# A change to a kernel

A Trainium2 kernel in Tile. Each change is traced through the code before it is run; then its result is given, and at the end why.

## The inputs

From the reference program:

~~~python
D_MODEL = 1024
BATCH = 1
SEQ = 1024
DEPTH = 2
N_EVEN = (DEPTH + 1) // 2
N_ODD = DEPTH // 2
HGRN_DIM = D_MODEL // 2
HGRN_HEAD_DIM = 128
HGRN_HEADS = HGRN_DIM // HGRN_HEAD_DIM
HGRN_CHUNK = 64
S5_DIM = D_MODEL - HGRN_DIM
S5_GROUP = 16
S5_GROUPS = S5_DIM // S5_GROUP
S5_STATE = 64
S5_DT_MIN = 1e-3
S5_DT_MAX = 1e-1
EVEN_IN = 4 * HGRN_DIM + S5_DIM
MLA_HEADS = 8
MLA_Q_RANK = 384
MLA_KV_RANK = 256
MLA_NOPE = 128
MLA_ROPE = 64
MLA_V = 128
MLA_QK = MLA_NOPE + MLA_ROPE
ODD_IN = MLA_Q_RANK + MLA_KV_RANK + MLA_ROPE
ROPE_THETA = 10000.0
Q_BLOCK = 128
D_FF = 2816
CONV_W = 3
EPS = 1e-6
kernel_name = "hybrid_hgrn2_s5_mla_convffn"
~~~

The reference program's inputs, by name, type and shape:

~~~text
x: float32 [1, 1024, 1024]
positions: int32 [1, 1024]
norm_mix_g: float32 [2, 1024]
norm_ffn_g: float32 [2, 1024]
final_norm_g: float32 [1024]
even_w_in: float32 [1, 1024, 2560]
hgrn_lb_logits: float32 [2, 512]
hgrn_norm_g: float32 [1, 512]
s5_a_re: float32 [1, 32, 64]
s5_a_im: float32 [1, 32, 64]
s5_log_dt: float32 [1, 32]
s5_b_re: float32 [1, 32, 64, 16]
s5_b_im: float32 [1, 32, 64, 16]
s5_c_re: float32 [1, 32, 16, 64]
s5_c_im: float32 [1, 32, 16, 64]
s5_d: float32 [1, 512]
s5_w_glu: float32 [1, 512, 512]
s5_b_glu: float32 [1, 512]
even_w_out: float32 [1, 1024, 1024]
odd_w_in: float32 [1, 1024, 704]
mla_q_norm_g: float32 [1, 384]
mla_w_uq: float32 [1, 384, 1536]
mla_kv_norm_g: float32 [1, 256]
mla_w_ukv: float32 [1, 256, 2048]
odd_w_out: float32 [1, 1024, 1024]
ffn_w_in: float32 [2, 1024, 5632]
ffn_conv_w: float32 [2, 3, 2816]
ffn_conv_b: float32 [2, 2816]
ffn_w_out: float32 [2, 2816, 1024]
~~~

## The kernel

This version passes the check below. Parts that the changes do not touch are left out, as marked.

~~~python
import math
from contextlib import ExitStack, contextmanager
import numpy as np
import concourse.bacc as bacc
import concourse.bass as bass
import concourse.tile as tile
from concourse import mybir
from concourse.bass_utils import run_bass_kernel_spmd
from concourse.masks import make_identity
F32 = mybir.dt.float32
F32R = mybir.dt.float32r
BF16 = mybir.dt.bfloat16
# ... lines 13 to 16 left out
P = 128
D = 1024
S = 1024
HALF = 512
KD = D // P
TB = HALF // P
FF = 2816
NF = FF // P
EPS = 1e-6
HG = 512
HEADS = 4
S5C = 8
NCH = S // S5C
GROUPS, STATE, GH = 32, 64, 16
GB = 4
# ... lines 32 to 37 stand in the diff
ROUND = 12582912.0
class Trunk:
    def __init__(self, ctx, tc, a, out):
        self.ctx, self.tc, self.nc, self.a, self.out = ctx, tc, tc.nc, a, out
        pool = lambda **k: ctx.enter_context(tc.tile_pool(reuse_waits="tile", **k))
        self.const = pool(name="const", bufs=1)
        self.big = pool(name="big", bufs=7)
# ... lines 45 to 53 stand in the diff
        with self.tc.tile_pool(name="ps", bufs=1, space=bass.MemoryType.PSUM, reuse_waits="tile") as self.ps:
            self.banks = banks
            yield
    def slot(self, tag, shape, dtype=F32, name="slot"):
        bufs = {"h": 2, "hn": 2, "g": 3}[tag]
        return self.big.tile(shape, dtype, tag=tag, name=name, bufs=bufs)
    def bank(self, name="bank", tag="mm"):
        return self.ps.tile([P, HALF], F32, tag=tag, name=name, bufs=self.banks[tag])
    def constants(self):
        nc, c = self.nc, self.const
        self.ident = c.tile([P, P], F32, name="ident")
        make_identity(nc, self.ident)
        self.ident16 = c.tile([P, P], BF16, name="ident16")
        nc.vector.tensor_copy(self.ident16, self.ident)
        mask = c.tile([P, P], F32, name="mask")
        nc.gpsimd.memset(mask, 0.0)
# ... lines 70 to 74 left out
    def split(self, hi, lo, src, scale=None):
        nc = self.nc
        if scale is None:
            nc.scalar.activation(hi, src, AF.Copy)
            nc.vector.tensor_tensor(out=lo, in0=src, in1=hi.bitcast(F32), op=ALU.subtract)
        else:
            if isinstance(scale, float):
                nc.scalar.activation(hi, src, AF.Copy, scale=scale)
            else:
                nc.scalar.activation(hi, src, AF.Identity, scale=scale)
            nc.vector.scalar_tensor_tensor(
                out=lo, in0=src, scalar=scale, in1=hi.bitcast(F32), op0=ALU.mult, op1=ALU.subtract
            )
    def weight(self, src):
        nc = self.nc
        if len(src.shape) == 4:
            _, k, h, c = src.shape
            n = h * c
            view = lambda t: t[:, : k * n].rearrange("p (k h c) -> p k h c", k=k, h=h)
# ... lines 94 to 102 stand in the diff
        else:
            nc.sync.dma_start(out=view(raw), in_=src)
        self.split(hi[:, : k * n], lo[:, : k * n], raw[:, : k * n])
        v = lambda t: t[:, : k * n].rearrange("p (k n) -> p k n", k=k)
        return v(hi), v(lo)
    def mm3(self, out, l, r, start, stop):
        mm = self.nc.tensor.matmul
        mm(out, l[0], r[0], start=start, stop=False)
        mm(out, l[0], r[1], start=False, stop=False)
        mm(out, l[1], r[0], start=False, stop=stop)
    def rstd(self, ss, n, width, tag="v"):
        nc, sm = self.nc, self.small
        v = sm.tile([P, 16], F32, tag=tag, name="v")[:, :width]
        i = sm.tile([P, 16], I32, tag=tag + "i", name="vi")[:, :width]
        y = sm.tile([P, 16], F32, tag=tag + "y", name="vy")[:, :width]
        t = sm.tile([P, 16], F32, tag=tag + "t", name="vt")[:, :width]
        nc.vector.tensor_scalar(out=v, in0=ss, scalar1=1.0 / n, scalar2=EPS, op0=ALU.mult, op1=ALU.add)
        nc.vector.tensor_scalar(
            out=i, in0=v.bitcast(I32), scalar1=1, scalar2=None, op0=ALU.logical_shift_right
        )
        nc.vector.tensor_scalar(
            out=y.bitcast(I32), in0=i, scalar1=-1, scalar2=0x5F375A86, op0=ALU.mult, op1=ALU.add
        )
        for _ in range(3):
            nc.vector.tensor_tensor(out=t, in0=y, in1=y, op=ALU.mult)
            nc.vector.scalar_tensor_tensor(out=t, in0=t, scalar=-0.5, in1=v, op0=ALU.mult, op1=ALU.mult)
            nc.vector.scalar_tensor_tensor(out=y, in0=t, scalar=1.5, in1=y, op0=ALU.add, op1=ALU.mult)
        return y
    def gain(self, row):
        t = self.w.tile([P, D], F32, tag="gain", name="gain", bufs=1)
        self.nc.sync.dma_start(out=t, in_=row.to_broadcast([P, D]))
        return t
    def norm_rows(self, h, g, batch=4, tags=("hn", "hn")):
        nc = self.nc
        hi = self.slot(tags[0], [P, KD, HALF], F32R, name="hn_hi")
        lo = self.slot(tags[1], [P, KD, HALF], F32R, name="hn_lo")
        ss = self.small.tile([P, TB], F32, tag="ss", name="ss")
        for b0 in range(0, TB, batch):
            xs = []
            for t in range(b0, b0 + batch):
                junk = self.small.tile([P, D], F32, tag="xn", name="junk")
                nc.scalar.activation(junk, h[:, t], AF.Square, accum_out=ss[:, t:t + 1])
            r = self.rstd(ss[:, b0:b0 + batch], D, batch)
            for t in range(b0, b0 + batch):
                xn = self.small.tile([P, D], F32, tag="xn", name="xn")
# ... lines 148 to 150 left out
                for q in range(2):
                    ps = self.bank(name="tps", tag="t")
                    for k in range(4):
                        nc.tensor.transpose(
                            ps[:, k * P:(k + 1) * P], xn[:, (4 * q + k) * P:(4 * q + k + 1) * P], self.ident
                        )
                    dst = lambda x: x[:, 4 * q:4 * q + 4, t * P:(t + 1) * P]
# ... lines 158 to 160 left out
        V = self.nc.vector
# ... lines 162 to 165 left out
        V.tensor_scalar(out=r, in0=x, scalar1=-88.0, scalar2=88.7, op0=ALU.max, op1=ALU.min)
        V.tensor_scalar(out=k, in0=r, scalar1=1.0 / math.log(2.0), scalar2=ROUND, op0=ALU.mult, op1=ALU.add)
        V.tensor_scalar(out=k, in0=k, scalar1=ROUND, scalar2=None, op0=ALU.subtract)
# ... lines 169 to 171 left out
        V.tensor_scalar(out=dst, in0=r, scalar1=1.0 / 5040.0, scalar2=None, op0=ALU.mult)
        for c in (1 / 720.0, 1 / 120.0, 1 / 24.0, 1 / 6.0, 0.5, 1.0):
            V.scalar_tensor_tensor(out=dst, in0=dst, scalar=c, in1=r, op0=ALU.add, op1=ALU.mult)
        V.tensor_scalar(out=k, in0=k, scalar1=127.0, scalar2=8388608.0, op0=ALU.add, op1=ALU.mult)
        V.tensor_copy(i, k)
        V.scalar_tensor_tensor(out=dst, in0=dst, scalar=1.0, in1=i.bitcast(F32), op0=ALU.add, op1=ALU.mult)
    def cmul(self, outr, outi, ar, ai, br, bi, t):
        V = self.nc.vector
        V.tensor_tensor(out=outr, in0=ar, in1=br, op=ALU.mult)
        V.tensor_tensor(out=t, in0=ai, in1=bi, op=ALU.mult)
        V.tensor_tensor(out=outr, in0=outr, in1=t, op=ALU.subtract)
        V.tensor_tensor(out=outi, in0=ar, in1=bi, op=ALU.mult)
        V.tensor_tensor(out=t, in0=ai, in1=br, op=ALU.mult)
        V.tensor_tensor(out=outi, in0=outi, in1=t, op=ALU.add)
    def turn_rows(self, src, rows, cols, name):
        ps = self.bank(name=name, tag="t")
        self.nc.tensor.transpose(ps[:cols, :rows], src, self.ident[:rows, :rows])
        return ps[:cols, :rows]
    def s5_setup(self, sp, setup_pool):
        nc, a = self.nc, self.a
        V = nc.vector
        G, H = GROUPS, GH
        st = {}
# ... lines 195 to 203 left out
        st.update(turn=turn, quarter=quarter)
        with setup_pool() as tp:
            tmp = lambda shape, name: tp.tile(shape, F32, name=name, bufs=1)
            cols = {}
            for name in ("a_re", "a_im"):
                rows = tmp([G, P], name + "_rows")
# ... lines 210 to 216 left out
            dt, mag, ang, n, sin, cos, t = (tmp([P, G], x) for x in ("dt", "mag", "ang5", "n5", "sin5", "cos5", "t5"))
# ... lines 218 to 238 left out
            for k in (1, 2, 4):
                lo, hi = slice(1, k + 1), slice(k + 1, 2 * k + 1)
# ... lines 241 to 266 left out
            wide = [P, G, H]
# ... lines 268 to 276 left out
            for dst, order, sc in ((z1, ("c_re", "c_im"), neg), (z2, ("c_im", "c_re"), -1.0)):
                rows = tp.tile([P, 4, P], F32, tag="crows", name="crows", bufs=1)
# ... lines 279 to 300 left out
    def s5_block(self, sp, st, b, u_dram, z_dram, zT):
        nc = self.nc
        V = nc.vector
        gs = slice(GB * b, GB * (b + 1))
        L = S5C
# ... lines 306 to 308 left out
        m, half = b // 2, b % 2
# ... lines 310 to 316 left out
        def power(n, z1, z2, p1, p2, name):
            wide = [P, GB, n, GH]
# ... lines 319 to 328 left out
        ps = self.bank(name="abps", tag="s5")
# ... lines 330 to 350 left out
        V.tensor_tensor(out=ks[:, :, :GH], in0=ks[:, :, :GH], in1=dd, op=ALU.add)
# ... lines 352 to 362 left out
        V.tensor_scalar(out=n, in0=f, scalar1=ROUND, scalar2=ROUND, op0=ALU.add, op1=ALU.subtract)
        V.tensor_tensor(out=f, in0=f, in1=n, op=ALU.subtract)
        sinE = t_(shape3, "sinE")
        nc.scalar.activation(sinE, f, AF.Sin, scale=st["turn"])
# ... lines 367 to 369 left out
        lps = self.bank(name="lsps", tag="s5")
# ... lines 371 to 380 left out
        V.tensor_tensor(out=loc, in0=loc, in1=cosE, op=ALU.mult)
        V.tensor_tensor(out=locs, in0=locs, in1=sinE, op=ALU.mult)
        V.tensor_tensor(out=loc, in0=loc, in1=locs, op=ALU.add)
# ... lines 384 to 390 left out
        V.tensor_tensor(out=w, in0=w, in1=cosE, op=ALU.mult)
        V.tensor_tensor(out=ws, in0=ws, in1=sinE, op=ALU.mult)
        s = t_(shape3, "s")
        V.memset(s[:, :, 0], 0.0)
        V.tensor_tensor(out=s[:, :, 1:], in0=w[:, :, :NCH - 1], in1=ws[:, :, :NCH - 1], op=ALU.subtract)
# ... lines 396 to 402 left out
        V.tensor_scalar(out=q, in0=q, scalar1=0.044715, scalar2=1.0, op0=ALU.mult, op1=ALU.add)
        V.tensor_tensor(out=q, in0=q, in1=y, op=ALU.mult)
        nc.scalar.activation(q, q, AF.Tanh, scale=math.sqrt(2 / math.pi))
        V.scalar_tensor_tensor(out=z, in0=q, scalar=1.0, in1=y, op0=ALU.add, op1=ALU.mult)
# ... lines 407 to 415 left out
        V = nc.vector
        t_ = lambda name: hp.tile([P, HALF], F32, tag="hm", name=name, bufs=6)
        f = t_("f")
        nc.scalar.activation(f, fps, AF.Tanh, scale=0.5)
# ... lines 420 to 422 left out
        V.tensor_scalar(out=kd, in0=f, scalar1=-1.0, scalar2=1.0, op0=ALU.mult, op1=ALU.add)
        V.tensor_copy(d1[:, ::64], f[:, ::64])
        V.memset(f[:, ::64], 0.0)
        V.tensor_tensor_scan(out=e1, data0=f, data1=d1, initial=0.0, op0=ALU.mult, op1=ALU.add)
# ... lines 427 to 429 left out
        V.tensor_tensor(out=kd, in0=kd, in1=inv, op=ALU.mult)
    def hgrn_head(self, hp, hd, kd, qd, el, v, state, first):
        nc = self.nc
        V = nc.vector
# ... lines 434 to 440 left out
        V.tensor_tensor(out=fk[:, 0::2], in0=el[:, 0::2], in1=el[:, 1::2], op=ALU.mult)
# ... lines 442 to 444 left out
        wide = [P, 8, 64]
        V.tensor_tensor(out=c8(qp), in0=c8(qd), in1=fq.unsqueeze(2).to_broadcast(wide), op=ALU.mult)
        V.tensor_tensor(out=c8(k2), in0=c8(kd), in1=fk.unsqueeze(2).to_broadcast(wide), op=ALU.mult)
        aps, tps = self.bank(name="attps", tag="t"), self.bank(name="k2ps", tag="t")
        mm = nc.tensor.matmul
# ... lines 450 to 455 left out
        att, kn = t_("att"), t_("kn2")
# ... lines 457 to 465 left out
        st = t_("st")
        ops = self.bank(name="ohps", tag="t")
# ... lines 468 to 483 left out
        V = nc.vector
        ss = hp.tile([P, TB * HEADS], F32, tag="hss", name="hss")
# ... lines 486 to 491 left out
        V.tensor_tensor(out=v, in0=v, in1=g, op=ALU.mult)
        vv = v.rearrange("p n (h d) -> p (n h) d", d=P)
        V.tensor_tensor(out=vv, in0=vv, in1=r.unsqueeze(2).to_broadcast([P, TB * HEADS, P]), op=ALU.mult)
        for hd in range(HEADS):
# ... lines 496 to 515 left out
        acc = [self.bank(name="tt") for _ in range(TB)]
        for k0 in range(0, KD, 2):
# ... lines 518 to 527 left out
    def even(self, x, hp, s5_pool, y_pool):
        nc, tc, a = self.nc, self.tc, self.a
        V = nc.vector
        w = a["even_w_in"][0]
        g_row = self.gain(a["norm_mix_g"][0:1])
        with tc.high_priority():
            hn = [self.norm_rows(x[0], g_row, batch=1)]
# ... lines 535 to 538 left out
        for m0 in range(0, 4, 2):
            for half in range(2):
                cs = slice(half * 64, half * 64 + 64)
# ... lines 542 to 552 left out
        V.tensor_tensor(out=mx[:, 0], in0=lg[:, 0], in1=lg[:, 1], op=ALU.max)
        V.tensor_tensor(out=lg, in0=lg, in1=mx.to_broadcast([P, 2, HEADS]), op=ALU.subtract)
        self.exp(e, lg, hp, "le")
        V.tensor_tensor(out=lbA, in0=e[:, 0], in1=e[:, 1], op=ALU.add)
        V.reciprocal(lbA, lbA)
        V.tensor_tensor(out=lbB, in0=e[:, 0], in1=lbA, op=ALU.mult)
        V.tensor_scalar(out=lbA, in0=lbB, scalar1=-0.5, scalar2=0.5, op0=ALU.mult, op1=ALU.add)
        V.tensor_tensor(out=lbB, in0=lbB, in1=lbA, op=ALU.add)
# ... lines 561 to 564 left out
        with s5_pool("s5") as tables:
            st = self.s5_setup(tables, lambda: s5_pool("s5_setup"))
            with s5_pool("s5_work") as sp:
# ... lines 568 to 574 left out
                def project(half, step):
# ... lines 576 to 583 left out
                    for h0 in range(0, HEADS, 2):
                        def gates(m, ps):
                            hd = h0 + m
                            el[half, hd] = hp.tile([P, 8], F32, tag="el", name="el", bufs=8)
# ... lines 588 to 613 left out
        with y_pool() as yp:
# ... lines 615 to 622 left out
            for half in range(2):
                hb = self.load_rows(half)
                tiles = [(y[half][:, 0, k], y[half][:, 1, k]) for y in (yb, ya) for k in range(4)]
                rows = a["even_w_out"][0]
# ... lines 627 to 629 left out
    def glu(self, yp, zT):
# ... lines 631 to 634 left out
        for half in range(2):
# ... lines 636 to 642 left out
            for m0 in range(0, 4, 2):
                wt = self.weight(a["s5_w_glu"][0][:, m0 * P:(m0 + 2) * P].rearrange("(k p) n -> p k n", p=P))
# ... lines 645 to 656 left out
    def ffn(self, L, h, pool, after=None):
        nc, tc = self.nc, self.tc
        w_in, w_out = self.a["ffn_w_in"][L], self.a["ffn_w_out"][L]
        taps = self.columns(pool, [self.a["ffn_conv_w"][L][i] for i in range(3)] + [self.a["ffn_conv_b"][L]], NF)
        g_row = self.gain(self.a["norm_ffn_g"][L:L + 1])
        carry = pool.tile([P, NF, 2], F32, name="carry", bufs=1)
        for half in range(2):
            with tc.high_priority():
                hn = self.norm_rows(h[half], g_row)
            for f0, f1 in ((0, 12), (12, NF)):
                g = []
                for f in range(f0, f1, 2):
# ... lines 669 to 671 left out
                    for base in (0, FF):
                        c0 = base + f * P
                        pair = [self.bank(name="au") for _ in range(2)]
                        for kc in range(2):
                            wt = self.weight(
# ... lines 677 to 690 left out
                    for m in range(2):
# ... lines 692 to 694 left out
                        self.split(gt[:, i, 0], gt[:, i, 1], gf)
                        g.append((gt[:, i, 0], gt[:, i, 1]))
                last = after is not None and f1 == NF
                self.project_rows(h[half], g, w_out[f0 * P:f1 * P], after=after if last else None, half=half)
    def conv_gate(self, pool, a, taps, carry, f, half):
# ... lines 700 to 705 left out
        nc.scalar.activation(ax[:, 2:], a, AF.Copy)
# ... lines 707 to 709 left out
        col = lambda i: taps[:, i, f:f + 1]
        nc.vector.tensor_scalar(out=t, in0=ax[:, 2:], scalar1=col(2), scalar2=col(3), op0=ALU.mult, op1=ALU.add)
        for s in (1, 0):
            nc.vector.scalar_tensor_tensor(
                out=t, in0=ax[:, s:s + HALF], scalar=col(s), in1=t, op0=ALU.mult, op1=ALU.add
# ... lines 715 to 726 stand in the diff
                r0 = k0 if not isinstance(w, list) else k0 % 4
                wt = self.weight(rows[r0 * P:(r0 + n) * P, cols].rearrange("(k p) n -> p k n", p=P))
                for t in range(TB):
                    for k in range(n):
                        kk = k0 + k
                        self.mm3(
                            acc[t],
                            [v[:, t * P:(t + 1) * P] for v in x[kk]],
                            [v[:, k] for v in wt],
                            kk == 0, kk == nk - 1,
                        )
            for t in range(TB):
                nc.vector.tensor_tensor(out=h[:, t, cols], in0=h[:, t, cols], in1=acc[t], op=ALU.add)
                if after is not None and col == 1:
                    after(h, half, t)
    def columns(self, pool, rows, n, name="cols"):
        nc = self.nc
        r = len(rows) * n
        assert r <= P
        t = self.small.tile([P, P], F32, tag="rows", name="rows")
        for i, row in enumerate(rows):
            nc.sync.dma_start(out=t[i * n:(i + 1) * n], in_=row.rearrange("(n p) -> n p", p=P))
        ps = self.bank(name="colps", tag="t")
        nc.tensor.transpose(ps[:, :r], t[:r], self.ident[:r, :r])
        c = pool.tile([P, len(rows), n], F32, name=name, bufs=1)
        nc.vector.tensor_copy(c, ps[:, :r].rearrange("p (i n) -> p i n", n=n))
        return c
    def rope_tables(self, pool):
# ... lines 755 to 763 left out
        ps = self.bank(name="posps")
# ... lines 765 to 767 left out
        wide = [P, nb, nf]
        ang, n = (pool.tile(wide, F32, name=x, bufs=1) for x in ("ang", "turns"))
        sin, cos = (pool.tile(wide, F32, name=x, bufs=1) for x in ("sin", "cos"))
        nc.vector.tensor_tensor(
            out=ang, in0=fr.unsqueeze(1).to_broadcast(wide), in1=pos.unsqueeze(2).to_broadcast(wide), op=ALU.mult
        )
        self.reduce(ang, n)
        self.trig(sin, cos, ang, n)
        return cos, sin
    def reduce(self, ang, n):
        V = self.nc.vector
        V.tensor_scalar(out=n, in0=ang, scalar1=1.0 / (2 * math.pi), scalar2=ROUND, op0=ALU.mult, op1=ALU.add)
        V.tensor_scalar(out=n, in0=n, scalar1=ROUND, scalar2=None, op0=ALU.subtract)
        for c in (TWO_PI_HI, TWO_PI_MID, TWO_PI_LO):
            V.scalar_tensor_tensor(out=ang, in0=n, scalar=-c, in1=ang, op0=ALU.mult, op1=ALU.add)
        lim = 3.1415925
        V.tensor_scalar(out=ang, in0=ang, scalar1=lim, scalar2=-lim, op0=ALU.min, op1=ALU.max)
    def trig(self, sin, cos, ang, n):
        nc = self.nc
        V = nc.vector
        nc.scalar.activation(sin, ang, AF.Sin)
        V.scalar_tensor_tensor(out=n, in0=ang, scalar=-1.0, in1=ang, op0=ALU.mult, op1=ALU.max)
        V.tensor_scalar(out=ang, in0=n, scalar1=-1.0, scalar2=math.pi / 2, op0=ALU.mult, op1=ALU.add)
        nc.scalar.activation(cos, ang, AF.Sin)
    def rotate(self, pool, dst, src, cos, sin):
        V = self.nc.vector
        n = dst.shape[1]
        x, y = src[:, :, : ROPE // 2], src[:, :, ROPE // 2:]
        t = pool.tile([P, 8, ROPE // 2], F32, tag="rot", name="rot")[:, :n]
        for o, u, v, op in ((dst[:, :, : ROPE // 2], cos, sin, ALU.subtract), (dst[:, :, ROPE // 2:], sin, cos, ALU.add)):
            V.tensor_tensor(out=o, in0=x, in1=u, op=ALU.mult)
            V.tensor_tensor(out=t, in0=y, in1=v, op=ALU.mult)
            V.tensor_tensor(out=o, in0=o, in1=t, op=op)
    def mla(self, h, keep, pool):
        nc, tc, a = self.nc, self.tc, self.a
# ... lines 803 to 816 stand in the diff
                    tags = ("hn", "hn") if half == 0 else ("h", "g")
                    hn.append(self.norm_rows(h[half], g_row, tags=tags))
                    nc.sync.dma_start(out=spill[half], in_=h[half])
# ... lines 820 to 882 stand in the diff
                    ps.rearrange("p (h c) -> p h c", h=MH),
# ... lines 884 to 895 stand in the diff
                        for k in range(2):
                            tt = t0 + t
                            self.mm3(
                                ps[:, t * 256:(t + 1) * 256],
                                [ck[:, i, k, tt * P:(tt + 1) * P] for i in range(2)],
# ... lines 901 to 941 stand in the diff
            ps = self.bank(name="knps")
            for k in range(2):
# ... lines 944 to 966 stand in the diff
                n = min(HALF, -(-kmax // 256) * 256 - c * HALF)
# ... lines 968 to 978 stand in the diff
                sc.append((ps, min(kmax, (c + 1) * HALF) - c * HALF))
            mx = sm.tile([P, 3], F32, tag="mx", name="mx", bufs=4)
            sv = sm.tile([P, 4], F32, tag="sv", name="sv", bufs=4)
            for c, (ps, n) in enumerate(sc):
                nc.vector.tensor_reduce(out=mx[:, c:c + 1], in_=ps[:, :n], axis=AX.X, op=ALU.max, negate=nch == 1)
# ... lines 984 to 989 left out
            for c, (ps, n) in enumerate(sc):
                nc.scalar.activation(
                    p[:, c * HALF:c * HALF + n], ps[:, :n], AF.Exp, bias=nm, accum_out=sv[:, c:c + 1]
                )
            tot = sv[:, 0:1]
            if nch == 2:
                tot = sv[:, 2:3]
                nc.vector.tensor_tensor(out=tot, in0=sv[:, 0:1], in1=sv[:, 1:2], op=ALU.add)
            nc.vector.reciprocal(out=sv[:, 3:4], in_=tot)
            nc.vector.tensor_scalar(
# ... lines 1000 to 1012 stand in the diff
                    if q is None:
                        off = P
                        nc.gpsimd.memset(hi[:, :P].bitcast(F32), 0.0)
                        nc.gpsimd.memset(lo[:, :P].bitcast(F32), 0.0)
                        continue
                    w = 256 * u + P * v
                    nc.tensor.transpose(ps[:, w:w + P], pb[q][:, kk * P:(kk + 1) * P], self.ident)
            self.split(hi[:, off:], lo[:, off:], ps[:, off:])
            for u, (kk, _) in enumerate(order[j:j + 2]):
                self.mm3(
                    ops[:, :256],
                    [vt[:, x, kk, e * VD:(e + 1) * VD] for x in range(2)],
                    [x[:, 256 * u:256 * u + 256] for x in (hi, lo)],
# ... lines 1026 to 1031 stand in the diff
    def final(self, g_row, pool):
        nc = self.nc
        def after(h, half, t):
            ss = pool.tile([P, 1], F32, tag="fss", name="fss")
            o = pool.tile([P, D], F32, tag="fo", name="o")
            nc.scalar.activation(o, h[:, t], AF.Square, accum_out=ss)
            r = self.rstd(ss, D, 1, "f")
            nc.vector.scalar_tensor_tensor(
                out=o, in0=h[:, t], scalar=r, in1=g_row, op0=ALU.mult, op1=ALU.mult
            )
            t0 = half * HALF + t * P
            nc.sync.dma_start(out=self.out[t0:t0 + P], in_=o)
        return after
    def load_rows(self, half):
        h = self.slot("h", [P, TB, D], name="h")
        for t in range(TB):
            t0 = half * HALF + t * P
            self.nc.sync.dma_start(out=h[:, t], in_=self.a["x"][0, t0:t0 + P])
        return h
def trunk(tc, a, out, parts=("mix0", "ffn0", "mix1", "ffn1")):
    with ExitStack() as ctx:
        T = Trunk(ctx, tc, a, out)
        pool = lambda n: tc.tile_pool(name=n, bufs=2, reuse_waits="tile")
        h = [T.load_rows(i) for i in range(2)]
        for part in parts:
            if part == "mix0":
# ... lines 1058 to 1064 stand in the diff
                with T.weights(5), T.psum(mm=6, t=2), pool(part) as fp:
                    last = None
                    if part == parts[-1]:
                        fin = fp.tile([P, D], F32, name="final_g", bufs=1)
                        tc.nc.sync.dma_start(
                            out=fin, in_=a["final_norm_g"].rearrange("(o d) -> o d", o=1).to_broadcast([P, D])
                        )
                        last = T.final(fin, fp)
                    T.ffn(L, h, fp, after=last)
INS = [
    "x", "positions", "norm_mix_g", "norm_ffn_g", "final_norm_g", "even_w_in", "hgrn_lb_logits",
    "hgrn_norm_g", "s5_a_re", "s5_a_im", "s5_log_dt", "s5_b_re", "s5_b_im", "s5_c_re", "s5_c_im",
    "s5_d", "s5_w_glu", "s5_b_glu", "even_w_out", "odd_w_in", "mla_q_norm_g", "mla_w_uq",
    "mla_kv_norm_g", "mla_w_ukv", "odd_w_out", "ffn_w_in", "ffn_conv_w", "ffn_conv_b", "ffn_w_out",
]
def build(shapes, **kw):
    nc = bacc.Bacc("TRN2", target_bir_lowering=False, num_devices=1, dynamic_dma_scratch_size=1024)
    a = {
        n: nc.dram_tensor(f"in_{n}", list(shapes[n]), I32 if n == "positions" else F32, kind="ExternalInput").ap()
        for n in INS
    }
    out = nc.dram_tensor("trunk_out", [S, D], F32, kind="ExternalOutput").ap()
# ... lines 1087 to 1094 left out
~~~

## The check

Each version is built for the chip and then run in the instruction-level simulator with its race detector on. The run must end, and the outputs must be finite and agree with the reference within bounds. A version can fail by a data race, a semaphore race, a deadlock, NaN or inf, wrong values, a read of memory that it has not written, or a refusal by the build. The simulator fills memory that was never written with NaN and refuses most reads of bytes that still belong to an earlier tile. Tile gives a tile its slot at its first write; tiles of one tag take their slots in the order in which the code first writes them, while other ready work may be reordered; a deadlock over slots is found when the kernel is built.

## Change 1, to the kernel above

~~~diff
--- before.py
+++ after.py
@@ -32,6 +32,8 @@
 QR, KVR, ROPE, NOPE, VD, MH = 384, 256, 64, 128, 128, 8
 QK = NOPE + ROPE
 ORDER = (0, 1, 2, 3)
+AHEAD = 2
+ROPE_LAG = 2
 TWO_PI_HI = 6.28125
 TWO_PI_MID = float(np.float32(2 * math.pi - TWO_PI_HI))
 TWO_PI_LO = float(np.float32(2 * math.pi - TWO_PI_HI - TWO_PI_MID))
@@ -45,9 +47,9 @@
         self.small = pool(name="small", bufs=2)
         self.constants()
     @contextmanager
-    def weights(self, bufs):
+    def weights(self, bufs, size=1024):
         with self.tc.tile_pool(name="w", bufs=2, reuse_waits="tile") as self.w:
-            self.wb = bufs
+            self.wb, self.wsize = bufs, size
             yield
     @contextmanager
     def psum(self, **banks):
@@ -94,9 +96,9 @@
         else:
             _, k, n = src.shape
             view = lambda t: t[:, : k * n].rearrange("p (k n) -> p k n", k=k)
-        raw = self.w.tile([P, 1024], F32, tag="raw", name="raw", bufs=2 if self.wb < 5 else 3)
-        hi = self.w.tile([P, 1024], F32R, tag="whi", name="whi", bufs=self.wb)
-        lo = self.w.tile([P, 1024], F32R, tag="wlo", name="wlo", bufs=self.wb)
+        raw = self.w.tile([P, self.wsize], F32, tag="raw", name="raw", bufs=2 if self.wb < 5 else 3)
+        hi = self.w.tile([P, self.wsize], F32R, tag="whi", name="whi", bufs=self.wb)
+        lo = self.w.tile([P, self.wsize], F32R, tag="wlo", name="wlo", bufs=self.wb)
         if len(src.shape) == 4:
             for i in range(k):
                 nc.sync.dma_start(out=view(raw)[:, i], in_=src[:, i])
@@ -715,12 +717,12 @@
             )
         nc.scalar.activation(t, t, AF.Silu)
         return t
-    def project_rows(self, h, x, w, after=None, half=0):
+    def project_rows(self, h, x, w, after=None, half=0, tags=("mm",) * TB):
         nc = self.nc
         nk = len(x)
         for col in range(2):
             cols = slice(col * HALF, (col + 1) * HALF)
-            acc = [self.bank(name="row") for _ in range(TB)]
+            acc = [self.bank(name="row", tag=tag) for tag in tags]
             for k0 in range(0, nk, 2):
                 n = min(2, nk - k0)
                 rows = w if not isinstance(w, list) else w[k0 // 4]
@@ -803,14 +805,16 @@
         NT = S // P
         w_in = a["odd_w_in"][0]
         w_uq, w_ukv = a["mla_w_uq"][0], a["mla_w_ukv"][0]
-        g_row = self.gain(a["norm_mix_g"][1:2])
         spill = [tc.dram_tile([P, TB, D], F32, name=f"h_spill{i}") for i in range(2)]
-        with self.psum(mm=6, t=2), pool("mla_in") as tp:
-            qg = self.columns(tp, [a["mla_q_norm_g"][0]], QR // P, "qg")
-            kg = self.columns(tp, [a["mla_kv_norm_g"][0]], KVR // P, "kg")
+        ka = keep.tile([P, S], F32R, name="ka", bufs=1)
+        kb = keep.tile([P, S], F32R, name="kb", bufs=1)
+        with self.weights(8, 768), self.psum(mm=6, t=2), pool("mla_in") as tp:
+            g_row = self.gain(a["norm_mix_g"][1:2])
+            gains = {}
+            for name, n in (("q", QR), ("kv", KVR)):
+                gains[name] = tp.tile([P, n], F32, name=name + "_gain", bufs=1)
+                nc.sync.dma_start(out=gains[name], in_=a[f"mla_{name}_norm_g"].to_broadcast([P, n]))
             cos, sin = self.rope_tables(tp)
-            ka = keep.tile([P, S], F32R, name="ka", bufs=1)
-            kb = keep.tile([P, S], F32R, name="kb", bufs=1)
             hn = []
             for half in range(2):
                 with tc.high_priority():
@@ -820,63 +824,23 @@
             cq = [self.slot("g", [P, QR // P, S], F32R, name=n) for n in ("cq_hi", "cq_lo")]
             ck = self.slot("h", [P, 2, KVR // P, S], F32R, name="ckv")
             qr = self.slot("h", [P, NT, MH * ROPE], F32, name="qr")
-            for half in range(2):
-                span = slice(half * HALF, (half + 1) * HALF)
-                for c0, n, r, gain in ((0, QR, QR, qg), (QR, KVR + ROPE, KVR, kg)):
-                    acc = [self.bank(name="low") for _ in range(TB)]
-                    for k0 in range(0, KD, 2):
-                        wt = self.weight(w_in[k0 * P:(k0 + 2) * P, c0:c0 + n].rearrange("(k p) n -> p k n", p=P))
-                        for t in range(TB):
-                            for k in range(2):
-                                self.mm3(
-                                    acc[t][:, :n],
-                                    [x[:, k0 + k, t * P:(t + 1) * P] for x in hn[half]],
-                                    [x[:, k] for x in wt],
-                                    k0 + k == 0, k0 + k == KD - 1,
-                                )
-                    ss = tp.tile([P, TB], F32, tag="lss", name="lss")
-                    low = tp.tile([P, TB, QR], F32, tag="low", name="low", bufs=1)
-                    for t in range(TB):
-                        nc.scalar.activation(low[:, t, :r], acc[t][:, :r], AF.Square, accum_out=ss[:, t:t + 1])
-                    rs = self.rstd(ss, r, TB, "l")
-                    if n > r:
-                        kr = tp.tile([P, TB, ROPE], F32, tag="kr", name="kr")
-                    for t in range(TB):
-                        nc.vector.tensor_scalar(
-                            out=low[:, t, :r], in0=acc[t][:, :r], scalar1=rs[:, t:t + 1], scalar2=None, op0=ALU.mult
-                        )
-                        if n > r:
-                            nc.scalar.activation(kr[:, t], acc[t][:, r:n], AF.Copy)
-                    for k in range(r // P):
-                        ps = self.bank(name="lps", tag="t")
-                        for t in range(TB):
-                            nc.tensor.transpose(ps[:, t * P:(t + 1) * P], low[:, t, k * P:(k + 1) * P], self.ident)
-                        if r == QR:
-                            dst = [x[:, k, span] for x in cq]
-                        else:
-                            dst = [ck[:, i, k, span] for i in range(2)]
-                        self.split(dst[0], dst[1], ps, scale=gain[:, 0, k:k + 1])
-                    if n > r:
-                        rr = tp.tile([P, TB, 2 * ROPE], F32, tag="rr", name="rr")
-                        self.rotate(tp, rr[:, :, :ROPE], kr, cos[:, half * TB:(half + 1) * TB], sin[:, half * TB:(half + 1) * TB])
-                        ps = self.bank(name="krps", tag="t")
-                        nc.gpsimd.tensor_copy(rr[:, :, ROPE:], rr[:, :, :ROPE])
-                        for t in range(TB):
-                            nc.tensor.transpose(ps[:, t * P:(t + 1) * P], rr[:, t], self.ident)
-                        for lo, x in ((slice(0, ROPE), ka), (slice(ROPE, P), kb)):
-                            y = kb if x is ka else ka
-                            nc.scalar.activation(y[lo, span], ps[lo], AF.Copy)
-                            nc.vector.tensor_tensor(
-                                out=x[lo, span], in0=ps[lo], in1=y[lo, span].bitcast(F32), op=ALU.subtract
-                            )
+            parts = (("q", 0, QR, QR, cq), ("kv", QR, KVR + ROPE, KVR, [ck[:, 0], ck[:, 1]]))
+            wts = {
+                name: [
+                    self.weight(w_in[k0 * P:(k0 + 2) * P, c0:c0 + n].rearrange("(k p) n -> p k n", p=P))
+                    for k0 in range(0, KD, 2)
+                ]
+                for name, c0, n, _, _ in parts
+            }
             wr = w_uq.rearrange("(k p) (h c) -> p k h c", p=P, c=QK)[:, :, :, NOPE:]
-            wa, wb = self.weight(wr[:, 0:2]), self.weight(wr[:, 2:3])
-            for t in range(NT):
+            wide = [P, MH, ROPE // 2]
+            rope = []
+            def q_rope(t):
+                if not rope:
+                    rope.extend([x[:, 0] for x in self.weight(wr[:, k:k + 1])] for k in range(3))
                 ps = self.bank(name="qrps")
                 for k in range(3):
-                    wk = [x[:, k] for x in wa] if k < 2 else [x[:, 0] for x in wb]
-                    self.mm3(ps, [x[:, k, t * P:(t + 1) * P] for x in cq], wk, k == 0, k == 2)
-                wide = [P, MH, ROPE // 2]
+                    self.mm3(ps, [x[:, k, t * P:(t + 1) * P] for x in cq], rope[k], k == 0, k == 2)
                 self.rotate(
                     tp,
                     qr[:, t].rearrange("p (h c) -> p h c", h=MH),
@@ -884,12 +848,65 @@
                     cos[:, t].unsqueeze(1).to_broadcast(wide),
                     sin[:, t].unsqueeze(1).to_broadcast(wide),
                 )
-        with self.psum(mm=2, sc=3, t=2, o=1), pool("attn") as at:
+            for t in range(NT):
+                half, tb = t // TB, t % TB
+                cols = slice(t * P, (t + 1) * P)
+                if tb == 0:
+                    kr = tp.tile([P, TB, ROPE], F32, tag="kr", name="kr")
+                ss = tp.tile([P, 2], F32, tag="lss", name="lss")
+                acc = []
+                for j, (name, c0, n, r, dst) in enumerate(parts):
+                    ps = self.bank(name="low")
+                    for k in range(KD):
+                        self.mm3(
+                            ps[:, :n],
+                            [x[:, k, tb * P:(tb + 1) * P] for x in hn[half]],
+                            [x[:, k % 2] for x in wts[name][k // 2]],
+                            k == 0, k == KD - 1,
+                        )
+                    low = tp.tile([P, QR], F32, tag="low", name="low", bufs=4)
+                    nc.scalar.activation(low[:, :r], ps[:, :r], AF.Square, scale=r ** -0.5, accum_out=ss[:, j:j + 1])
+                    acc.append((ps, low))
+                nc.scalar.activation(kr[:, tb], acc[1][0][:, KVR:KVR + ROPE], AF.Copy)
+                rs = self.rstd(ss, 1, 2, "l")
+                for j, (name, c0, n, r, dst) in enumerate(parts):
+                    ps, low = acc[j]
+                    nc.vector.scalar_tensor_tensor(
+                        out=low[:, :r], in0=ps[:, :r], scalar=rs[:, j:j + 1], in1=gains[name], op0=ALU.mult, op1=ALU.mult
+                    )
+                    ps = self.bank(name="lps", tag="t")
+                    for k in range(r // P):
+                        nc.tensor.transpose(ps[:, k * P:(k + 1) * P], low[:, k * P:(k + 1) * P], self.ident)
+                    self.split(dst[0][:, :, cols], dst[1][:, :, cols], ps[:, :r].rearrange("p (k n) -> p k n", n=P))
+                if tb == TB - 1:
+                    span = slice(half * HALF, (half + 1) * HALF)
+                    rr = tp.tile([P, TB, 2 * ROPE], F32, tag="rr", name="rr")
+                    self.rotate(tp, rr[:, :, :ROPE], kr, cos[:, half * TB:(half + 1) * TB], sin[:, half * TB:(half + 1) * TB])
+                    ps = self.bank(name="krps", tag="t")
+                    nc.gpsimd.tensor_copy(rr[:, :, ROPE:], rr[:, :, :ROPE])
+                    for u in range(TB):
+                        nc.tensor.transpose(ps[:, u * P:(u + 1) * P], rr[:, u], self.ident)
+                    for lo, x in ((slice(0, ROPE), ka), (slice(ROPE, P), kb)):
+                        y = kb if x is ka else ka
+                        nc.scalar.activation(y[lo, span], ps[lo], AF.Copy)
+                        nc.vector.tensor_tensor(
+                            out=x[lo, span], in0=ps[lo], in1=y[lo, span].bitcast(F32), op=ALU.subtract
+                        )
+                if t >= ROPE_LAG:
+                    q_rope(t - ROPE_LAG)
+            for t in range(NT - ROPE_LAG, NT):
+                q_rope(t)
+        with self.weights(3), self.psum(mm=2, sc=3, t=2, o=1), pool("attn") as at:
             o = [tc.dram_tile([P, MH, HALF], F32, name=f"o_spill{i}") for i in range(2)]
-            for hp in range(MH // 2):
-                wkv = self.weight(w_ukv[:, hp * 512:(hp + 1) * 512].rearrange("(k p) n -> p k n", p=P))
-                vt = self.slot("g", [P, 2, NT, 2 * VD], F32R, name="vt")
-                wv = [x.rearrange("p k (e n) -> p k e n", e=2)[:, :, :, NOPE:] for x in wkv]
+            wkv, heads, vt, scored, last = {}, {}, {}, [], {}
+            def prepare(hd):
+                hp, e = hd // 2, hd % 2
+                if e == 0:
+                    wkv[hp] = self.weight(w_ukv[:, hp * 512:(hp + 1) * 512].rearrange("(k p) n -> p k n", p=P))
+                heads[hd] = self.head(at, hd, e, wkv[hp], w_uq, cq, ck, qr)
+            def values(hp):
+                vt[hp] = self.slot("g", [P, 2, NT, 2 * VD], F32R, name="vt")
+                wv = [x.rearrange("p k (e n) -> p k e n", e=2)[:, :, :, NOPE:] for x in wkv[hp]]
                 for t0 in range(0, NT, 2):
                     ps = self.bank(name="vps")
                     for t in range(2):
@@ -901,41 +918,48 @@
                                 [x[:, k] for x in wv],
                                 k == 0, k == 1,
                             )
-                    self.split(vt[:, 0, t0:t0 + 2], vt[:, 1, t0:t0 + 2], ps.rearrange("p (t n) -> p t n", t=2))
-                qb = [self.slot("hn", [P, 3, S], F32R, name="qb") for _ in range(2)]
-                for half in range(2):
-                    span = slice(half * HALF, (half + 1) * HALF)
-                    ps = self.bank(name="qsps", tag="t")
-                    for t in range(TB):
-                        nc.tensor.transpose(
-                            ps[:, t * P:(t + 1) * P], qr[:, half * TB + t, hp * P:(hp + 1) * P], self.ident
-                        )
-                    for e in range(2):
-                        hi, lo = slice(e * ROPE, (e + 1) * ROPE), slice((1 - e) * ROPE, (2 - e) * ROPE)
-                        st = qb[e][:, 2, span]
-                        self.split(st[hi], st[lo], ps[hi], scale=QK ** -0.5)
-                for e in range(2):
-                    self.head(at, 2 * hp + e, e, wkv, w_uq, cq, ck, qb[e], (ka, kb)[e], (kb, ka)[e], vt, o)
+                    self.split(vt[hp][:, 0, t0:t0 + 2], vt[hp][:, 1, t0:t0 + 2], ps.rearrange("p (t n) -> p t n", t=2))
+            def weigh():
+                hd, i, pb = scored.pop(0)
+                if hd // 2 not in vt:
+                    values(hd // 2)
+                self.mix(at, hd, hd % 2, i, pb, vt[hd // 2], o[i // 2], last.get(i // 2) if hd == MH - 1 else None)
+            for hd in range(MH):
+                prepare(hd)
+                for i in ORDER:
+                    scored.append((hd, i, self.scores(at, hd % 2, i, heads[hd], (ka, kb)[hd % 2], (kb, ka)[hd % 2])))
+                    if len(scored) > AHEAD:
+                        weigh()
+                    if hd == MH - 1 and i == ORDER[0]:
+                        last[0] = self.gather(o[0], MH - 1)
+            while scored:
+                weigh()
             h2 = []
-        with self.psum(mm=6, t=2):
             for half in range(2):
                 hb = self.slot("h", [P, TB, D], name="h")
                 nc.sync.dma_start(out=hb, in_=spill[half])
                 h2.append(hb)
-                hi = self.slot("g", [P, MH, HALF], F32R, name="o_hi")
-                lo = self.slot("g", [P, MH, HALF], F32R, name="o_lo")
-                ob = self.slot("hn", [P, MH, HALF], F32, name="o_rows")
-                nc.sync.dma_start(out=ob, in_=o[half])
-                for k in range(MH):
-                    self.split(hi[:, k], lo[:, k], ob[:, k])
-                self.project_rows(hb, [(hi[:, k], lo[:, k]) for k in range(MH)], a["odd_w_out"][0])
+                hi, lo = last[0] if half == 0 else self.gather(o[1], MH)
+                self.project_rows(
+                    hb, [(hi[:, k], lo[:, k]) for k in range(MH)], a["odd_w_out"][0], tags=("mm", "mm", "sc", "sc")
+                )
         return h2
-    def head(self, at, hd, e, wkv, w_uq, cq, ck, qb, ka, kb, vt, o):
+    def gather(self, o, n):
+        hi = self.slot("g", [P, MH, HALF], F32R, name="o_hi")
+        lo = self.slot("g", [P, MH, HALF], F32R, name="o_lo")
+        rows = self.slot("hn", [P, MH, HALF], F32, name="o_rows")
+        self.nc.sync.dma_start(out=rows[:, :n], in_=o[:, :n])
+        for k in range(n):
+            self.split(hi[:, k], lo[:, k], rows[:, k])
+        return hi, lo
+    def head(self, at, hd, e, wkv, w_uq, cq, ck, qr):
         nc = self.nc
         scale = QK ** -0.5
         wq = self.weight(w_uq[:, hd * QK:hd * QK + NOPE].rearrange("(k p) n -> p k n", p=P))
-        NT = S // P
-        kn, qn, qs = [], [], []
+        qb = self.slot("hn", [P, 3, S], F32R, name="qb")
+        kn = []
+        pair = slice((hd - e) * ROPE, (hd - e + 2) * ROPE)
+        hi, lo = slice(e * ROPE, (e + 1) * ROPE), slice((1 - e) * ROPE, (2 - e) * ROPE)
         for half in range(2):
             span = slice(half * HALF, (half + 1) * HALF)
             kt = at.tile([P, 2, HALF], F32R, tag="kn", name="kn", bufs=4)
@@ -944,23 +968,26 @@
                 self.mm3(ps, [x[:, k, e * 256:e * 256 + NOPE] for x in wkv], [ck[:, i, k, span] for i in range(2)], k == 0, k == 1)
             self.split(kt[:, 0], kt[:, 1], ps)
             kn.append(kt)
-            qt = qb[:, 0:2, span]
             ps = self.bank(name="qnps")
             for k in range(3):
                 self.mm3(ps, [x[:, k] for x in wq], [x[:, k, span] for x in cq], k == 0, k == 2)
-            self.split(qt[:, 0], qt[:, 1], ps, scale=scale)
-            qn.append(qt)
-            qs.append(qb[:, 2, span])
-        for i in ORDER:
-            self.attend(at, hd, e, i, qn[i // 2], qs[i // 2], kn, ka, kb, vt, o[i // 2])
-    def attend(self, at, hd, e, i, qt, st, kn, ka, kb, vt, o):
+            self.split(qb[:, 0, span], qb[:, 1, span], ps, scale=scale)
+            ps = self.bank(name="qsps", tag="t")
+            for t in range(TB):
+                nc.tensor.transpose(ps[:, t * P:(t + 1) * P], qr[:, half * TB + t, pair], self.ident)
+            st = qb[:, 2, span]
+            self.split(st[hi], st[lo], ps[hi], scale=scale)
+        return kn, qb
+    def scores(self, at, e, i, head, ka, kb):
         nc = self.nc
         sm = self.small
+        kn, qb = head
+        hr = slice(e * ROPE, (e + 1) * ROPE)
         pb = []
         for b in (2 * i, 2 * i + 1):
-            rows = slice((b % TB) * P, (b % TB + 1) * P)
+            rows = slice(b * P, (b + 1) * P)
             kmax = (b + 1) * P
-            p = at.tile([P, S], F32, tag="p", name="p", bufs=4)
+            p = at.tile([P, S], F32, tag="p", name="p", bufs=6)
             nch = -(-kmax // HALF)
             sc = []
             for c in range(nch):
@@ -968,11 +995,10 @@
                 cols = slice(c * HALF, c * HALF + n)
                 ps = self.bank(name="score", tag="sc")
                 mm = nc.tensor.matmul
-                self.mm3(ps[:, :n], [qt[:, j, rows] for j in range(2)], [kn[c][:, j, :n] for j in range(2)], True, False)
+                self.mm3(ps[:, :n], [qb[:, j, rows] for j in range(2)], [kn[c][:, j, :n] for j in range(2)], True, False)
                 diag = kmax > c * HALF and kmax <= (c + 1) * HALF
-                mm(ps[:, :n], st[:, rows], ka[:, cols], start=False, stop=False)
-                hr = slice(e * ROPE, (e + 1) * ROPE)
-                mm(ps[:, :n], st[hr, rows], kb[hr, cols], start=False, stop=not diag)
+                mm(ps[:, :n], qb[:, 2, rows], ka[:, cols], start=False, stop=False)
+                mm(ps[:, :n], qb[hr, 2, rows], kb[hr, cols], start=False, stop=not diag)
                 if diag:
                     d0 = b * P - c * HALF
                     mm(ps[:, d0:d0 + P], self.ident16, self.mask16, start=False, stop=True)
@@ -1000,13 +1026,16 @@
                 out=p[:, :kmax], in0=p[:, :kmax], scalar1=sv[:, 3:4], scalar2=None, op0=ALU.mult
             )
             pb.append(p)
+        return pb
+    def mix(self, at, hd, e, i, pb, vt, o, direct=None):
+        nc = self.nc
         ops = self.bank(name="ops", tag="o")
         kA, kB = 2 * i, 2 * i + 1
         order = [(kB, (None, 1)), (kA, (0, 1))] + [(kk, (0, 1)) for kk in range(kA)]
         for j in range(0, len(order), 2):
             ps = self.bank(name="ptps", tag="t")
-            hi = at.tile([P, HALF], F32R, tag="pth", name="pth", bufs=4)
-            lo = at.tile([P, HALF], F32R, tag="ptl", name="ptl", bufs=4)
+            hi = at.tile([P, HALF], F32R, tag="pth", name="pth", bufs=3)
+            lo = at.tile([P, HALF], F32R, tag="ptl", name="ptl", bufs=3)
             off = 0
             for u, (kk, src) in enumerate(order[j:j + 2]):
                 for v, q in enumerate(src):
@@ -1026,6 +1055,9 @@
                     j + u == 0, j + u == len(order) - 1,
                 )
         c0 = (kA % TB) * P
+        if direct is not None:
+            self.split(direct[0][:, hd, c0:c0 + 256], direct[1][:, hd, c0:c0 + 256], ops[:, :256])
+            return
         ot = at.tile([P, 256], F32, tag="ot", name="ot")
         nc.scalar.activation(ot, ops[:, :256], AF.Copy)
         nc.sync.dma_start(out=o[:, hd, c0:c0 + 256], in_=ot)
@@ -1058,7 +1090,7 @@
                 with T.weights(3), T.psum(mm=4, t=2, s5=2), pool("hgrn") as hp:
                     h = T.even(h, hp, pool, lambda: pool("mix_out"))
             elif part == "mix1":
-                with T.weights(3), pool("mla") as keep:
+                with pool("mla") as keep:
                     h = T.mla(h, keep, pool)
             else:
                 L = int(part[3])
~~~

### Trace

1. The hunks, in order.
- Constants: `AHEAD = 2`, `ROPE_LAG = 2`.
- `weights` and `weight`: tiles of tags raw, whi, wlo are sized `self.wsize`.
- `project_rows`: one PSUM tag per accumulator.
- Top of `mla`: `ka`, `kb` move up; `weights(8, 768)` opens inside; gains become broadcast rows.
- Low projection: eight weights are loaded first into `wts`; a loop over token tiles `t`; `q_rope` lags by two and loads three more weights.
- Attention: `weights(3)`, a pipeline of `prepare`, `scores`, `weigh`; early `gather(o[0], 7)` on tags g, g, hn.
- The output projection stays in the attention PSUM pool with tags mm, mm, sc, sc.
- `head` takes `qb` (tag hn) and transposes `qr` itself.
- `p` goes to 6 bufs, `pth` and `ptl` to 3; `mix` gains `direct`.
- `trunk`: the outer `weights(3)` for mix1 is removed.

2. Weight sizes against 768. The q weight has k=2, n=384, giving 768. The kv weight has k=2, n=320, giving 640. A rope weight `wr[:, k:k + 1]` has k=1, h=8, c=64, giving 512. All fit. Attention returns to 1024, which `wkv` (2×512) fills exactly.

3. Slots of whi and wlo in the first block: 8 each. The comprehension `wts = {name: [self.weight(...) for k0 in range(0, KD, 2)] ...}` makes 4 weights for each of 2 parts, so 8 hi tiles and 8 lo tiles. Each is written at once by `self.split(hi[:, : k * n], lo[:, : k * n], raw[:, : k * n])`. All 8 slots of each tag are taken before the `t` loop starts.

4. How long are they held? The loop reads `wts[name][k // 2]` for k = 0..7, for both parts, on every t = 0..7. So every one of the 8 tiles has a last reader at t = 7, and none is released earlier.

5. The rope weights. At t = 2, `q_rope(0)` finds `rope` empty and calls `self.weight` three times: tiles 9, 10, 11 of whi and wlo, from the same pool with `bufs=self.wb` = 8. Tile 9 gets a slot only when a `wts` tile is released, which by step 4 is after the `low` matmuls of t = 7. Three releases are needed, and all come then. This is a deadlock only if the t = 7 matmuls depend on something behind the rope weights.

6. What waits behind them: `q_rope(0)` writes `ps = self.bank(name="qrps")`, tag mm, with `self.mm3(ps, ..., rope[k], k == 0, k == 2)`. Its first write is the matmul that reads `rope[0]`, the hi and lo of tile 9.

7. Order of first writes in tag mm in this block, after `posps`: low q0, low kv0, low q1, low kv1, low q2, low kv2, qrps0, low q3, low kv3, qrps1, and so on to low q7, low kv7. `self.bank(name="low")` has the default tag mm, the same as qrps. Tiles of one tag are first written in code order, so low q3 is first written after qrps0.

8. Can reordering of ready work save it? Free banks exist: mm has 6, and the tiles of t = 0..2 are released once their `scalar_tensor_tensor` has read them. The obstacle is order, not count. Low q3 to low kv7 all follow qrps0 within the tag, so they cannot overtake it. The chain is:
- the first write of qrps0 needs rope weight 9;
- rope weight 9 needs a whi slot;
- a whi slot needs the matmuls of low q7, the last readers of `wts["q"][0]`;
- low q7's first write comes after qrps0's first write.
The chain closes on itself. It holds on every schedule and is a cycle over slots, which is found at build.

9. Is raw part of it? With `wb` = 8, raw has 3 bufs. The eight `wts` raws rotate freely. The three rope raws take the 3 slots and hold them while their splits wait. No later weight in this block needs raw, so it adds nothing.

10. Space, as a possible earlier refusal. The first w pool has raw 3×3 KiB, whi 8×3, wlo 8×3 and gain 4, totalling 61 KiB. The old one had raw 2×4, whi 3×4, wlo 3×4 and gain 4, totalling 36 KiB. `low` stays at 6 KiB (4×1.5), and the gains add 2.5 KiB. `big` holds seven slots of 16 KiB, 112 KiB. `keep` holds 8 KiB. The lines of `rope_tables` and of the constants are left out, so the total cannot be formed. The FFN phase carries a w pool of 12+20+20+4 = 56 KiB plus its own tiles. In attention `p` grows by 8 KiB, `pth` and `ptl` shrink by 4, and gain's 4 is gone.

11. Operands in the low loop. `scalar_tensor_tensor(out=low, in0=ps, scalar=rs, in1=gains[name])` has one PSUM input and one SBUF input, which is legal on VectorE. `Square` with `scale=r ** -0.5` accumulates the mean square, and `self.rstd(ss, 1, 2, "l")` divides by 1. Both columns of `ss` are written before it is read. `kr[:, tb]` is written for tb 0..3 before `rotate`. `q_rope(t - 2)` reads columns of `cq` written two trips earlier.

12. Tag h, 2 slots: `ck` and `qr` follow the spills of `h[0]` and `h[1]`. With `tags = ("h", "g")` for half 1, the hi tile takes the slot of `h[0]`, and `ck` takes that of `h[1]` after its spill. `qr` then needs the slot of `hn[1]`'s hi tile, last read by the low matmuls of t = 7. `qr` is first written in `q_rope(0)`, which reads qrps0. So qrps0..5 could not be released before t = 7. They would occupy mm banks: qrps0..4 precede low q7 and hold 5 of 6 banks, and t = 7 needs two low banks live together, since `rs` needs both columns of `ss`. That is a second cycle: qrps0..4 plus low q7 fill 6 banks, and low kv7 finds none. Low q7 does read `hn[1]`, but low kv7 reads it too, so the hi tile stays held.

13. Attention, briefly. Tag p: three scored entries of two tiles each make 6, matching `bufs=6`. Tag whi with 3 slots: at hd = 2, wkv0 was last read by `values(0)` during hd = 0, so it is free. At hd = 7, i = 0, `gather` takes g slots: both `cq` tiles end in `head(7)`, `vt[3]` holds the third, so `o_hi` and `o_lo` fit. However, head 6's i = 3 mix (to `o[1]`) comes later, while i = 0, 1 of head 6 have already written `o[0]`, so the gather reads written rows. `direct` fills column block 7 for i = 0, 1; for i = 2, 3 `last.get(1)` is None and the spill path runs. Nothing here comes ahead of the first block.

14. Weighing. The cycle of step 8 is certain: eight resident weights fill all 8 slots until t = 7, while the rope weights at t = 2 gate tag mm. Step 12 gives an independent cycle through `qr` and the mm banks. A refusal for space is possible, but the printed lines do not show it. The forecast is a deadlock over slots, found when the kernel is built.

Verdict before the run: it deadlocks (chance of passing: 4 in 100).

### Result

The version deadlocked.

~~~text
DeadlockException: Deadlock detected!
Tile whi_9473 (needed by I-9476, InstActivation from kernel.py::80) is waiting for a slot of tag 'whi' (without tag= or offset=, a tile's tag is its name) of pool 'w' (bufs=8); all of that tag's slots are held by whi_9169, whi_9175, whi_9181, whi_9187, whi_9193, whi_9199, whi_9205, whi_9211.
If the tiles on a line above must be live at the same time, raise bufs= for their tag or give some of them another tag.
  line 1124, in kernel: nc = build({n: v.shape for n, v in arrays.items()})
  line 1119, in build: with tile.TileContext(nc, schedule_with_timeline_sim=True) as tc:
~~~

## Trying a fix

Step 8 found it: `whi_9473` is the first rope weight, and `whi_9169` to `whi_9211` are the eight `wts` tiles in `bufs=8`. `ROPE_LAG = 2` sets it off. A lag of 7 puts `q_rope(0)` behind low kv7, which also cures step 12; six would not.

~~~diff
--- before.py
+++ after.py
@@ -34,5 +34,5 @@
 ORDER = (0, 1, 2, 3)
 AHEAD = 2
-ROPE_LAG = 2
+ROPE_LAG = 7
 TWO_PI_HI = 6.28125
 TWO_PI_MID = float(np.float32(2 * math.pi - TWO_PI_HI))
~~~

All sixteen `low` tiles now come before qrps0 in tag mm, so their matmuls free the `wts` slots for the three rope weights and the h slot for `qr`. No tile grows, so space is unchanged. Seven `q_rope` calls now follow the loop, with less overlap. The risk left is a fault in attention that this one hid; the slot counts there, including the early gather, come out even. Chance of passing: 84 in 100.

The patched version passed the check.

The pass confirms that with `ROPE_LAG = 7` no cycle over slots remains and that attention hid no second fault; it was not run on a chip. That six would fail follows from the code and was not run. It would fail by the slots of step 8 alone: only qrps0 would come before low q7 in tag mm, so the banks of step 12 would suffice. The patch cures the fault for the check. It gives up the interleaving of `q_rope` with the projections in the code: only `q_rope(0)` stays in the loop, after its last projections. With the tags as they stand, a shorter lag needs at least one further whi slot. By the bank count of step 12, a lag of 3 or more needs no further slot for `qr`; the lag of 2 does.

## Why change 1 failed

The rule is the check's own: tiles of one tag are first written in code order. The first write by a consumer of a late weight therefore must not precede, in a shared tag (here the PSUM tag mm), the matmuls whose end frees that weight's slot. The message shows only the whi edge; the mm edge comes from the code.

Before the change each `wt` served one `k0` step of four accumulators and was released, and the rope weights came after the low projections.

On a chip. The build stops while the instructions are being ordered, so no program exists and nothing reaches a chip.

The trace in hindsight. Step 8 decided it, on the counts of steps 3 to 5. Step 4 stands: t = 7 reads all 8 tiles. Step 6 is inexact in saying that the first write of qrps0 reads the hi and lo of tile 9: the first matmul of `mm3` reads `r[0]`, the hi alone. The cycle needs no more than that.

Step 13 is false in "wkv0 was last read by `values(0)` during hd = 0": `prepare(1)` passes `wkv[0]` to `self.head`, whose `knps` matmuls read it for hd = 1. That read still comes before hd = 2, so the slot is free as the step concluded.

Step 10 left a refusal for space open, because it rested on left-out lines; the patched version changes no tile size and passed, so there was none. The `qr` cycle of step 12 is not in the message, and no run tested it apart from the first. The patched version removes it too, since `qr` is first written after the last `low` matmuls in the code. The pass also bears out the rest of step 13, whose attention lines stand unchanged in the patched version.

To carry over. When a change keeps weights resident across a loop, count them against the tag's bufs and look for any further tile of that tag written before their last read. If together they exceed the bufs, check whether the late tile's consumer comes before those last readers in the first-write order of any shared tag, in PSUM or in SBUF.
